# A change to a kernel

A Trainium2 kernel in raw Bass. Each change is traced through the code before it is run; then its result is given, and at the end why.

## The inputs

From the reference program:

~~~python
D_MODEL = 1024
BATCH = 1
SEQ = 512
DEPTH = 2
N_MIXERS = 2
N_SUBLAYERS = 3
ATTN_HEADS = 8
ATTN_HEAD_DIM = D_MODEL // (2 * ATTN_HEADS)
ATTN_V_DIM = 2 * ATTN_HEAD_DIM
Q_BLOCK = 128
NUM_BUCKETS = 32
MAX_DISTANCE = 128
HGRN_EXPAND = 128
HGRN_HEADS = D_MODEL // HGRN_EXPAND
HGRN_FORGET_DIM = HGRN_HEADS * HGRN_EXPAND
HGRN_HEAD_V = D_MODEL // HGRN_HEADS
HGRN_CHUNK = 64
D_FF = 2816
N_ATTN_LAYERS = (DEPTH + 1) // 2
N_HGRN_LAYERS = DEPTH // 2
EPS = 1e-6
DEPTH_2 = 1
GLA_HEADS = 4
GLA_DK = 48
GLA_DV = 96
GLA_GATE_RANK = 16
GLA_GATE_NORM = 16.0
GLA_CHUNK = 64
DSA_HEADS = 6
DSA_DH = 64
IDX_HEADS = 4
IDX_DIM = 32
TOPK_MAX = 256
QUERY_BLOCK = 128
POOL_GROUPS = 4
POOL_GC = 64
POOL_WINDOWS = (2, 4, 8, 16)
REL_BUCKETS = 32
REL_MAX_DIST = 128
GLA_W = GLA_HEADS * GLA_DV
DSA_W = DSA_HEADS * DSA_DH
POOL_W = POOL_GROUPS * POOL_GC
D_MIX = GLA_W + DSA_W + POOL_W
IN_COLS = sum(IN_SIZES)
_drawn_inputs = setup_inputs
def setup_inputs(seed=0):
    out = dict(first_inputs(seed))
    for name, value in second_inputs(seed + 1).items():
        if name != "x":
            out[name + "_2"] = value
    return out
def setup_inputs(seed=0):
    import zlib
    import numpy as np
    out = dict(_drawn_inputs(seed))
    spreads = {}
    factors = {'norm_g': 4.046,
     'attn_q_gain': 8.0,
     'attn_k_gain': 8.0,
     'attn_subln_gain': 8.0,
     'hgrn_out_gain': 25.08,
     'gla_gate_b_2': 18.137,
     'gla_norm_g_2': 22.685,
     'rel_bias_2': 64.0,
     'pool_scale_2': 18.654,
     'norm_g_2': 3.616,
     'gla_gate_w2_2': 3.954}
    for name, (base, spread) in spreads.items():
        noise = np.random.default_rng([zlib.crc32(name.encode()), seed]).standard_normal(out[name].shape)
        drawn = base * np.exp(spread * noise) if base else spread * noise
        out[name] = jnp.asarray(drawn.astype(out[name].dtype))
    for name, factor in factors.items():
        out[name] = (out[name] * factor).astype(out[name].dtype)
    return out
~~~

## The kernel

This version passes the check below. Parts that the changes do not touch are left out, as marked.

~~~python
from contextlib import ExitStack
import concourse.bass as bass
from concourse import mybir
P = 128
T = 512
D = 1024
KD = D // P
TT = T // P
FF = 2816
KF = FF // P
KH = KF // 2
SLOT = KH * P
# ... lines 13 to 63 left out
FIRST = {}
# ... lines 65 to 67 left out
    FIRST[_name] = _at
# ... lines 69 to 77 left out
        self.eng, self.own, self.count, self.last, self.i, self.per = eng, own, {}, None, None, {}
    def __call__(self, ins, sem=None):
        sem = sem or self.own
        ins.then_inc(sem, 1)
        self.count[sem.name] = self.count.get(sem.name, 0) + 1
        self.last = sem
# ... lines 84 to 88 left out
    def settle(self):
        if self.last is not None:
            self.eng.wait_ge(self.last, self.value(self.last))
# ... lines 92 to 105 left out
def program(nc, x, c, ada_w, ada_b, norm_g, ffn_w_in, ffn_w_down, attn_w_qkv, attn_w_o, attn_q_gain,
# ... lines 107 to 110 left out
    with ctx:
        def sb(name, shape, dt=F32, where=ctx):
            return where.enter_context(nc.sbuf_tensor(name, shape, dt))
        def sem(name):
            return ctx.enter_context(nc.semaphore(name))
        xT = sb("xT", [P, KD, T])
# ... lines 117 to 123 left out
        ident = sb("ident", [P, P])
        ones = sb("ones", [P, P])
        halves = sb("halves", [P, P])
        rows = sb("rows", [P, 2, P])
        cols = sb("cols", [P, 2, P])
        mod = sb("mod", [P, 18 * KD])
        cact = sb("cact", [P, KD])
        scale_col = sb("scale_col", [P, KD])
        gate_col = sb("gate_col", [P, KD])
        small = sb("small", [P, 64])
        sumsq = sb("sumsq", [P, T])
        sq = sb("sq", [P, T])
        rstd = sb("rstd", [P, T])
        lnt = sb("lnt", [P, T])
        tmp = sb("tmp", [P, 4, T])
# ... lines 139 to 145 left out
        x_rows = sb("x_rows", [P, TT, D], F32, ph)
# ... lines 147 to 210 left out
        B = [ctx.enter_context(nc.psum_tensor(f"bank{i}", [P, T], F32)) for i in range(8)]
# ... lines 212 to 237 left out
        sq_ready = sem("sq_ready")
        sum_ready = sem("sum_ready")
        rms_ps = sem("rms_ps")
        rstd_ready = sem("rstd_ready")
# ... lines 242 to 313 left out
        pl_d = sem("pl_d")
        pl_y = sem("pl_y")
        pl_o = sem("pl_o")
        ki_in = sem("ki_in")
        ix_k = sem("ix_k")
# ... lines 319 to 325 stand in the diff
        C_C, C_HG, C_LB, C_SUB, C_PS, C_QG, C_KG, C_GB, C_GN, C_AB = 64, 72, 80, 88, 89, 91, 92, 93, 95, 96
        L_EPS, L_ONE, L_NLAM, L_ZERO = 0, 1, 2, 3
        eps_c, one_c, nlam_c = small[:, 0:1], small[:, 1:2], small[:, 2:3]
        lb_c, lb1_c = small[:, 8:16], small[:, 16:24]
        subg_c = small[:, 3:4]
        qg_c = small[:, 4:5]
# ... lines 332 to 346 left out
        def landings(n):
            total = 0
            for m in range(n % 4, n + 1, 4):
                if m >= FIRST["OUT"]:
                    total += 2
                elif m >= FIRST["P2"]:
                    total += len(SECOND[m - FIRST["P2"]][2])
# ... lines 354 to 361 stand in the diff
            pool.wait_ge(ada_used, plus(i, 8, 8 * (q - 1) + kk - 3 if 8 * (q - 2) + kk >= 4 else 8))
            pool.dma_start(ada[:, kk % 4, :], ada_v[l, kk, :, col]).then_inc(ada_landed[kk % 4], 16)
        def ada_loads(pool, q0, parts):
            with pool.Fori(0, parts) as i:
                for kk in range(8):
                    load_ada(pool, q0, kk, q0 // 9, bass.ds(plus(i, D, (q0 % 9) * D), D), i)
# ... lines 368 to 379 left out
        def sibling(h, v, side):
            nb = T >> (v + 1)
            half = totals(h, v).rearrange("p (b two) -> p b two", two=2)[:, :, side:side + 1]
            return half.broadcast_to((P, nb, 1 << v))
# ... lines 384 to 404 left out
        HALVED = {FIRST[name] + 2: m for m, name in enumerate(NEXT)}
        HALF = KD * P // 2
        def first_half_hi(act, line, m):
            n = FIRST[NEXT[m]] + 2
            act.wait_ge(landed[n % 4], landings(n))
            act.wait_ge(half_used, m + 1)
            line(nc.scalar.activation(w_hi[:, n % 2, 0:HALF], raw[:, n % 4, 0:HALF], ACT.Copy), half_hi)
        def first_half_lo(dve, line, m):
            n = FIRST[NEXT[m]] + 2
# ... lines 414 to 424 left out
        def split_hi(act, line, n, i=None):
# ... lines 426 to 429 left out
            if n in HALVED:
                act.wait_ge(used, n - 1)
                line(nc.scalar.activation(w_hi[:, n % 2, HALF:KD * P], raw[:, n % 4, HALF:KD * P], ACT.Copy), hi_ready)
# ... lines 433 to 436 left out
            if k == 9:
                line(nc.scalar.activation(w_hi[0:GV, n % 2, 0:GH * P], raw[0:GV, n % 4, 0:GH * P], ACT.Copy))
                line(nc.scalar.activation(w_hi[:, n % 2, GH * P:9 * P], raw[:, n % 4, GH * P:9 * P], ACT.Copy), hi_ready)
            else:
                line(nc.scalar.activation(w_hi[:, n % 2, 0:k * P], raw[:, n % 4, 0:k * P], ACT.Copy), hi_ready)
        def split_lo(dve, line, n, i=None):
# ... lines 443 to 458 left out
        def residual_dve(dve, line, n, j, i=None):
            jj = plus(i, 2, j)
            dve.wait_ge(used, plus(i, 4, n + 1))
            bank = B[j % 2]
            xj = xT[:, bass.ds(jj, 1), :].rearrange("p a n -> p (a n)") if i is not None else xT[:, j, :]
# ... lines 464 to 469 stand in the diff
                return
            dve.wait_ge(sq_ready, line.value(x_ready))
            line(nc.vector.tensor_tensor(sumsq[:, :], sumsq[:, :], sq[:, :], ALU.add), sum_ready)
        def residual_act(act, line, n, count, j, i=None):
# ... lines 474 to 478 left out
            xj = xT[:, bass.ds(jj, 1), :].rearrange("p a n -> p (a n)") if i is not None else xT[:, j, :]
            line(nc.scalar.activation(sq[:, :], xj, ACT.Square), sq_ready)
# ... lines 481 to 495 left out
        def product_pair(pe, m, banks):
            n = FIRST[NEXT[m]]
# ... lines 498 to 513 left out
        def product_part(pe, n, bank, part, waits=None):
            for k in range(4 * part, 4 * part + 4):
# ... lines 516 to 520 left out
                nc.tensor.matmul(bank[:, :], wh, xh, start=(k == 0), stop=False)
                nc.tensor.matmul(bank[:, :], wh, xl, start=False, stop=False)
                last = nc.tensor.matmul(bank[:, :], wl, xh, start=False, stop=(k == KD - 1))
            if part == 1:
                last.then_inc(used, 1)
        def product_rows(pe, n, bank, width=P, waits=None):
# ... lines 527 to 529 left out
            for t in range(TT):
                o = bank[:, t * width:(t + 1) * width]
# ... lines 532 to 539 left out
        def norm_pe(pe, m):
            pe.wait_ge(sum_ready, (KD - 1) * (m + 1))
            nc.tensor.matmul(B[5][:, :], ones[:, :], sumsq[:, :], start=True, stop=False)
            pe.wait_ge(sq_ready, KD * (m + 1))
            nc.tensor.matmul(B[5][:, :], ones[:, :], sq[:, :], start=False, stop=True).then_inc(rms_ps, 1)
        def norm_act(act, line, m, after):
            if m == 0:
                nc.scalar.preload_act_table_set("natural_log_exp_and_others")
            act.wait_ge(rms_ps, m + 1)
# ... lines 549 to 556 stand in the diff
                line(nc.scalar.activation(h_hi[:, j, :], tmp[:, j % 4, :], ACT.Identity, bias=shift), hhi_ready)
                if j == 5:
                    first_half_hi(act, line, m)
            if after:
                nc.scalar.preload_act_table(after)
        def norm_dve(dve, line, m):
            if m < 6:
                line(nc.vector.tensor_scalar(scale_col[:, :], mod[:, 24 * m + 8:24 * m + 16], 1.0, None, ALU.add))
                if m:
                    line(nc.vector.tensor_scalar(gate_col[:, :], mod[:, 24 * m + 16:24 * m + 24],
                                                 1.0 if m % 3 == 1 else 0.5, None, ALU.mult))
                line.settle()
                line(nc.vector.tensor_tensor(scale_col[:, :], scale_col[:, :], cols[:, 0, 8 * m:8 * m + 8], ALU.mult))
            else:
                line(nc.vector.tensor_copy(scale_col[:, :], cols[:, 0, 8 * m:8 * m + 8]))
                line(nc.vector.memset(gate_col[:, :], 1.0))
            dve.wait_ge(rms_ps, m + 1)
# ... lines 574 to 581 stand in the diff
                line(nc.vector.scalar_tensor_tensor(out=h_lo[:, j, :], in0=tmp[:, j % 4, :], scalar=shift,
                                                    in1=h_hi[:, j, :].bitcast(F32), op0=ALU.add,
                                                    op1=ALU.subtract), h_ready)
            for j in range(KD):
                if j >= 4:
                    dve.wait_ge(h_ready, KD * m + j - 3)
                line(nc.vector.scalar_tensor_tensor(out=tmp[:, j % 4, :], in0=xT[:, j, :],
                                                    scalar=scale_col[:, j:j + 1], in1=rstd[:, :],
                                                    op0=ALU.mult, op1=ALU.mult), t_ready)
                if j:
                    lower(j - 1)
            lower(KD - 1)
            first_half_lo(dve, line, m)
        NORM_OF = {"F0": 0, "QKV": 1, "F1": 2, "F2": 3, "HIN": 4, "F3": 5, "P2": 6}
        RES_OF = {"F0": 1, "WO": 2, "F1": 3, "F2": 4, "HO": 5, "F3": 6, "OUT": 7}
        def ffn_pe(pe, name, fidx, q0, parts):
            n0 = FIRST[name]
# ... lines 599 to 608 left out
            up(n0, None, 0, parts > 0)
            if parts:
                with pe.Fori(0, parts - 1) as i:
                    up(n0 + 4, i, 1, True)
            k = max(parts, 1)
# ... lines 614 to 617 left out
            with pe.Fori(0, KD // 2) as i:
                for s in range(2):
                    pe.wait_ge(x_ready, plus(i, 2, xb + s - 1))
                    bank = B[s][:, :]
                    for b in range(2):
                        n = n0 + UP + 2 * s + b
                        pe.wait_ge(lo_ready, plus(i, 4, n + 1))
                        for k in range(KH):
                            f = b * KH + k
                            wh, wl = w_hi[:, n % 2, k * P:(k + 1) * P], w_lo[:, n % 2, k * P:(k + 1) * P]
                            nc.tensor.matmul(bank, wh, g_hi[:, f, :], start=(f == 0), stop=False)
                            nc.tensor.matmul(bank, wh, g_lo[:, f, :], start=False, stop=False)
                            last = nc.tensor.matmul(bank, wl, g_hi[:, f, :], start=False, stop=(f == KF - 1))
                        last.then_inc(used, 1)
        def ada_pe(pe, q, i=None):
            pe.wait_ge(ada_used, plus(i, 8, 8 * q))
            for j in range(KD):
                col = B[4][:, bass.ds(plus(i, 8, 8 * q + j), 1)] if i is not None else B[4][:, 8 * q + j:8 * q + j + 1]
                last = nc.tensor.matmul(col, ada_sum[:, j * P:(j + 1) * P], ones[:, 0:1], start=True, stop=True)
# ... lines 637 to 651 left out
        def bias_act(act, line, h):
            act.wait_ge(bias_ps, h + 1)
            line(nc.scalar.activation(bias_rep(h)[:, 0:T], B[4 + h % 2][:, :], ACT.Copy), bias_sb)
        def bias_tails_act(act, line):
            for g in range(4):
                h0, n = 4 * g, 4 if g < 3 else 2
                rep = bias_rep0[:, h0:h0 + n, T:640] if h0 < HEADS else bias_rep1[:, h0 - HEADS:h0 - HEADS + n, T:640]
                line(nc.scalar.activation(rep, B[g][:, 0:n * P].rearrange("p (h n) -> p h n", n=P), ACT.Copy), bias_sb)
        def ada_first_pe(pe, kk):
            pe.wait_ge(first_landed[kk], 16)
            for half in range(2):
                last = nc.tensor.matmul(B[6 + half][0:1, :], cact[:, kk:kk + 1],
                                        first_tile(0, kk)[:, half * T:(half + 1) * T],
# ... lines 665 to 667 left out
        def ada_row_act(act, line):
            act.wait_ge(row_ps, 1)
            for half in range(2):
                line(nc.scalar.activation(tmp[0:1, half, :], B[6 + half][0:1, :], ACT.Copy), row_sb)
# ... lines 672 to 678 left out
        def ada_dve(dve, line, q, kk, i=None):
# ... lines 680 to 693 left out
        def ada_take(dve, line, q0, parts):
            dve.wait_ge(ada_done, q0 + parts)
            a, b = 8 * q0, 8 * (q0 + parts)
            m = min(b, P)
            if a < m:
                line(nc.vector.tensor_tensor(mod[:, a:m], B[4][:, a:m], cols[:, 1, a:m], ALU.add))
            if b > P:
                line(nc.vector.tensor_tensor(mod[:, P:b], B[4][:, P:b], cols[:, 0, C_AB:C_AB + b - P], ALU.add))
            line.settle()
        def ffn_act(act, line, name, fidx, parts):
            n0 = FIRST[name]
            def up(n, i, m):
                for s in range(2):
# ... lines 707 to 713 left out
                    line(nc.scalar.activation(sq[:, :], B[2 * s][:, :], ACT.Silu), silu_ready)
                    act.wait_ge(gt_ready, plus(i, 2, f0 + 1))
                    fi = g_hi[:, bass.ds(plus(i, 2, 2 * m + s), 1), :].rearrange("p a n -> p (a n)")
                    line(nc.scalar.activation(fi, tmp[:, s, :], ACT.Copy), ghi_ready)
# ... lines 718 to 727 left out
            line.loop(0, KD // 2 - 1, lambda i: down(n0 + UP, i, 0), ((hi_ready, 4), (sq_ready, 2)))
            down(n0 + UP + 4 * (KD // 2 - 1), None, KD // 2 - 1)
        def ffn_dve(dve, line, name, fidx, q0, parts):
            n0 = FIRST[name]
            def up(n, i, m, with_ada):
                for s in range(2):
# ... lines 734 to 742 left out
                    line(nc.vector.tensor_tensor(tmp[:, s, :], sq[:, :], B[2 * s + 1][:, :], ALU.mult), gt_ready)
# ... lines 744 to 752 left out
            up(n0, None, 0, parts > 0)
            line.loop(1, parts, lambda i: up(n0 + 4, i, 1, True), per + ((ada_used, 8),))
            k = max(parts, 1)
            line.loop(k, KF // 2 - 1, lambda i: up(n0 + 4 * k, i, k, False), per)
            up(n0 + 4 * (KF // 2 - 1), None, KF // 2 - 1, False)
            if parts:
                ada_take(dve, line, q0, parts)
# ... lines 760 to 766 left out
            line.loop(0, KD // 2 - 1, lambda i: down(n0 + UP, i, 0), ((lo_ready, 4), (x_ready, 2), (sum_ready, 2)))
            down(n0 + UP + 4 * (KD // 2 - 1), None, KD // 2 - 1)
        def back_pe(pe, name, ybase, tiles, rows_of=None, pair=None, by_tile=False):
            xb = KD * RES_OF[name]
            for j in range(KD):
# ... lines 772 to 777 left out
                xs = [tuple(half[0:(rows_of[k] if rows_of else P)] for half in (pair or y_pair)(k)) for k in range(tiles)]
                product(pe, FIRST[name] + j, B[j % 2][:, :], xs, waits=(y_ready, ybase) if by_tile and j == 0 else None,
                        rows_of=rows_of)
        def back_act(act, line, name):
            for j in range(KD):
# ... lines 783 to 788 stand in the diff
                    split_lo(dve, line, FIRST[name] + j + 1)
                residual_dve(dve, line, FIRST[name] + j, j)
        def score_bank(u, comps, cc):
            return B[3 + cc] if comps == 2 else B[2 + u % 2]
        def rows_pe(pe, base, heads, comps, q_of, k_of, v_of, o_rows, ready, extra):
            n = heads * TT
            at = at1 if comps == 2 else at2
            def step(u):
# ... lines 797 to 808 left out
                if 2 <= u < n + 2:
# ... lines 810 to 814 left out
                    for k in range(i + 1):
                        last = nc.tensor.transpose(B[5][:, k * P:(k + 1) * P],
                                                   a_of(comps)[:, m % 3, 0, k * P:(k + 1) * P], ident[:, :])
# ... lines 818 to 838 left out
        def m_col(u, cc):
            return small[:, 24 + 2 * (u % 3) + cc:25 + 2 * (u % 3) + cc]
        def l_col(u, cc):
            return small[:, 32 + 2 * (u % 3) + cc:33 + 2 * (u % 3) + cc]
        def rows_dve(dve, line, base, heads, comps, extra):
            s_t = a_of(comps)
            n = heads * TT
            def maxima(u):
# ... lines 847 to 851 left out
                for cc in range(comps):
                    if comps == 2:
                        bias = toep1[:, h, T - w:T]
                        line(nc.vector.tensor_tensor_reduce(out=s_t[:, u % 3, cc, 0:w],
                                                            in0=score_bank(u, comps, cc)[:, 0:w],
                                                            in1=bias, scale=1.0, scalar=LOW, op0=ALU.add, op1=ALU.max,
                                                            accum_out=m_col(u, cc)))
                    else:
                        bias = toepr[:, h % 3, T - w:T]
                        if i == 0:
                            dve.wait_ge(toep_sw[h % 3], 16 * (h // 3 + 1))
                        line(nc.vector.scalar_tensor_tensor(out=s_t[:, u % 3, 0, 0:w],
                                                            in0=score_bank(u, comps, cc)[:, 0:w],
                                                            scalar=HD ** -0.5, in1=bias, op0=ALU.mult, op1=ALU.add))
                        line.settle()
                        line(nc.vector.tensor_tensor_reduce(out=s_t[:, u % 3, 0, 0:w], in0=s_t[:, u % 3, 0, 0:w],
                                                            in1=chosen(i), scale=1.0, scalar=LOW, op0=ALU.add,
# ... lines 869 to 871 left out
                line(nc.vector.tensor_scalar(small[:, c0:c0 + comps], small[:, c0:c0 + comps], -1.0, None,
# ... lines 873 to 899 left out
        def rows_act(act, line, base, pv_base, heads, comps, extra):
# ... lines 901 to 903 left out
            def step(u):
                if u < n:
# ... lines 906 to 908 left out
                    for cc in range(comps):
                        line(nc.scalar.activation(s_t[:, u % 3, cc, 0:w], s_t[:, u % 3, cc, 0:w], ACT.Exp,
                                                  bias=m_col(u, cc), accum_out=l_col(u, cc)),
# ... lines 912 to 941 left out
        def head_out_dve(dve, line, m, osb, gain, ors, y, gate=None, y1=None):
# ... lines 943 to 967 left out
        def attention_pe(pe):
            n0 = FIRST["QKV"]
            def sums(h):
# ... lines 971 to 973 left out
                nc.tensor.matmul(B[7][:, :], ones[:, :], osq1[:, :], start=True, stop=True).then_inc(o_ss, 1)
            def aux(b):
# ... lines 976 to 978 left out
                if b % 3 < 2:
                    nc.tensor.matmul(B[2][:, :], halves[:, :], sq[:, :], start=True, stop=True).then_inc(headss, 1)
# ... lines 981 to 1074 left out
        def product_quarter(pe, n, bank, part, waits=None):
# ... lines 1076 to 1086 left out
        def hgrn_pe(pe):
# ... lines 1088 to 1115 left out
            def sums(h):
# ... lines 1117 to 1119 left out
                nc.tensor.matmul(B[7][:, :], ones[:, :], sq[:, :], start=True, stop=True).then_inc(o_ss, 1)
# ... lines 1121 to 1283 left out
        def hgrn_dve(dve, line):
# ... lines 1285 to 1335 left out
            def scaled(h):
# ... lines 1337 to 1416 left out
        def y_act(act, line, m):
            y_made(act, m)
            if m == 0:
                act.wait_ge(used, FIRST["OUT"])
# ... lines 1421 to 1427 left out
        def out_part(pe, j, ms):
            n = FIRST["OUT"] + j
            if ms[0] == 0:
# ... lines 1431 to 1433 left out
                else:
                    pe.wait_ge(x_ready, KD * RES_OF["OUT"] + j - 1)
# ... lines 1436 to 1489 left out
        def second_pe(pe):
# ... lines 1491 to 1539 left out
            def state_in(t):
# ... lines 1541 to 1546 left out
                for ch in range(7):
                    r0, bank = 64 * (ch % 2), B[5 + 2 * (ch % 2)]
# ... lines 1549 to 1554 left out
            def gla_scores(h):
                t, r = divmod(h, 2)
                rows_ = slice(64 * r, 64 * r + GK)
# ... lines 1558 to 1562 left out
                for c_ in range(TT):
                    s = slice(c_ * P, (c_ + 1) * P)
                    last = t_.matmul(B[2][:, s], z["gk"][rows_, t, s], z["gq"][rows_, t, s], start=True, stop=True)
                last.then_inc(gl_A, 1)
            def gla_out(h):
                t, r = divmod(h, 2)
                rows_ = slice(64 * r, 64 * r + GK)
# ... lines 1570 to 1573 left out
                for c_ in range(TT):
                    s = slice(c_ * P, (c_ + 1) * P)
# ... lines 1576 to 1583 left out
            def gla_sum(h):
# ... lines 1585 to 1588 left out
                t_.matmul(B[7][:, :], ones[0:GV, :], sq[0:GV, :], start=True, stop=True).then_inc(o_ss, 1)
# ... lines 1590 to 1596 left out
            step = rows_pe(pe, U2, DH, 1,
# ... lines 1598 to 1600 left out
                           lambda h: slice(64 * (h % 2), 64 * (h % 2) + 64), ready, ())
# ... lines 1602 to 1638 left out
                    if u == 2:
                        pe.wait_ge(gl_s, 2)
                    step(u)
            for j in range(2):
# ... lines 1643 to 1650 stand in the diff
            def evict(b):
                kind, t, _ = SECOND[b]
                act.wait_ge(used, n0 + b + 1)
                if kind in NATURAL:
# ... lines 1655 to 1661 left out
                    line(s_.activation(tmp[:, m % 2, :], B[b % 2][:, :], ACT.Copy), epi_free)
# ... lines 1663 to 1666 left out
                line(s_.activation(dst, B[b % 2][:, :], ACT.Copy), epi_free)
            def value_out(kind, t):
                act.wait_ge(vt_ps, turned_at((kind, t)))
                line(s_.activation(z[kind][:, :, t * P:(t + 1) * P],
                                   B[4][:, :].rearrange("p (t n) -> p t n", n=P), ACT.Copy), vt_out)
            def mix_weights():
                act.wait_ge(vt_ps, turned_at("wi"))
                line(s_.activation(z["wi"][:, :, :],
                                   B[4][:, 0:32 * TT].rearrange("p (t n) -> p t n", n=32)[:, :, 16:16 + IH],
                                   ACT.Copy, scale=IH ** -0.5), vt_out)
            def decay_log():
                for t in range(2):
                    act.wait_ge(gl_u, t + 1)
                    line(s_.activation(tmp[:, 2 + t, :], tmp[:, 2 + t, :], ACT.Exp))
                    line.settle()
                    line(s_.activation(tmp[:, 2 + t, :], tmp[:, 2 + t, :], ACT.Ln, bias=one_c), gl_l)
            def relu(n):
# ... lines 1684 to 1687 left out
                line(s_.activation(work[:, 4 + n % 2, 0:(i + 1) * P], B[2 + n % 2][:, 0:(i + 1) * P], ACT.Relu,
                                   scale=32.0 ** -0.5), ix_r)
# ... lines 1690 to 1694 left out
            def decays(t):
# ... lines 1696 to 1702 left out
                line(s_.activation(gE[:, 0, :], bt, ACT.Exp, scale=-1.0 / 16))
                line(s_.activation(gE[:, 1, :], bt, ACT.Exp, scale=1.0 / 16))
                for ch in range(8):
                    s = slice(64 * ch, 64 * ch + 64)
                    line(s_.activation(gE[:, 2, s], tmp[:, 2 + t, s], ACT.Exp, scale=1.0 / 16,
                                       bias=gend[:, t, ch:ch + 1]), gl_e if ch == 7 else None)
            def keys_out(t):
                act.wait_ge(vt_ps, turned_at("k%d" % t))
                line(s_.activation(work[:, 2 + t, :], B[4][:, :], ACT.Copy), vt_out)
            def gla_scores(h):
# ... lines 1713 to 1715 left out
                line(s_.activation(at2[:, h % 2, :], B[2][:, :], ACT.Copy), gl_a)
            def gla_out(h):
# ... lines 1718 to 1721 left out
                line(s_.activation(o2[0:GV, h % 2, :], B[6][0:GV, :], ACT.Copy))
                line(s_.activation(sq[0:GV, :], B[6][0:GV, :], ACT.Square), o_sq)
            def gla_scale(h):
# ... lines 1725 to 1727 left out
                line(s_.activation(lnt[0:GV, :], B[7][0:GV, :], ACT.Ln, bias=eps_c[0:GV], scale=1.0 / GV))
                line.settle()
                line(s_.activation(rstd[0:GV, :], lnt[0:GV, :], ACT.Exp, scale=-0.5), o_rs)
            def out_pair(h):
# ... lines 1732 to 1734 left out
                line(s_.activation(z["dq"][:, h // 2, :], B[6][:, :], ACT.Copy), o_sq)
# ... lines 1736 to 1984 left out
        def _(sp):
            sp.dma_start(x_rows[:, :, :], x[0].rearrange("(t p) d -> p t d", p=P)).then_inc(setup2, 16)
            def slot(n, k):
                return raw[:, n % 4, 0:k * P].rearrange("p (k n) -> p k n", n=P)
            def load(n, src, i=None, k=KD):
                if n >= 4 or i is not None:
                    sp.wait_ge(lo_ready, plus(i, 4, n - 3))
                sp.dma_start(slot(n, k), src).then_inc(landed[n % 4], 16)
            for kk in range(KD):
                for q in range(2):
                    sp.dma_start(first_tile(q, kk), ada_v[0, kk, :, q * D:(q + 1) * D])\
                        .then_inc(first_landed[8 * q + kk], 16)
            def feed_forward(name, l, s, q0, parts):
                n0 = FIRST[name]
# ... lines 1999 to 2006 left out
                if parts > k:
                    with sp.Fori(0, parts - k) as i:
                        up(n0 + 4 * k, i, k, True)
                    k = parts
                with sp.Fori(0, KF // 2 - k) as i:
                    up(n0 + 4 * k, i, k, False)
                with sp.Fori(0, KD // 2) as i:
                    for b in range(4):
                        load(n0 + UP + b, down_v[l, s, b % 2, :, :, bass.ds(plus(i, 2 * P, (b // 2) * P), P)], i, KH)
            def plain(name, view, count, width=None):
                with sp.Fori(0, count // 4) as i:
                    for b in range(4):
                        load(FIRST[name] + b, view[:, :, bass.ds(plus(i, 4 * P, b * P), P)], i)
            feed_forward(*FFN[0])
            with sp.Fori(0, 2) as i:
                for b in range(12):
                    sp.wait_ge(lo_ready, plus(i, 12, FIRST["QKV"] + b - 3))
                    sp.dma_start(slot(b, KD), qkv_v[0][:, :, bass.ds(plus(i, 4 * P, (b % 3) * D + (b // 3) * P), P)])\
# ... lines 2025 to 2028 left out
            for b, (kind, j) in enumerate(HORDER):
                col = HCOL[kind] * D + j * P
                load(FIRST["HIN"] + b, hin_v[0][:, :, col:col + P])
# ... lines 2032 to 2034 left out
            for b, (kind, t, pieces) in enumerate(SECOND):
                n = FIRST["P2"] + b
                sp.wait_ge(lo_ready, n - 3)
                for m, (col, width, at) in enumerate(pieces):
                    sp.dma_start(slot(n, KD)[:, :, at:at + width],
                                 in2_v[0][:, :, col:col + width]).then_inc(landed[n % 4], 16)
            for j in range(KD):
                n = FIRST["OUT"] + j
                sp.wait_ge(lo_ready, n - 3)
                sp.dma_start(slot(n, 9)[0:GV, 0:GH, :],
                             w_out_2[0, 0:GH * GV, j * P:(j + 1) * P].rearrange("(k p) n -> p k n", p=GV))\
                    .then_inc(landed[n % 4], 16)
                sp.dma_start(slot(n, 9)[:, GH:9, :],
# ... lines 2048 to 2057 stand in the diff
            g = nc.gpsimd
            line(g.memset(ident[:, :], 0.0))
            line.settle()
            line(g.affine_select(out=ident[:, :], in_=ident[:, :], compare_op=ALU.not_equal, fill=1.0, base=0,
                                 pattern=[[-1, P]], channel_multiplier=1), ident_ready)
# ... lines 2063 to 2088 left out
            for kk in range(KD):
                load_ada(pool, 2, kk, 0, slice(2 * D, 3 * D))
# ... lines 2091 to 2093 left out
            pool.wait_ge(used, FIRST["P2"])
            second_pool(pool, line)
        @block.scalar
        def _(act):
# ... lines 2098 to 2114 left out
            def square(j):
                act.wait_ge(x_ready, j + 1)
                if j:
                    act.wait_ge(sum_ready, j)
                line(s.activation(sq[:, :], xT[:, j, :], ACT.Square), sq_ready)
# ... lines 2120 to 2122 left out
            line(s.activation(cact[:, :], cols[:, 0, C_C:C_C + 8], ACT.Silu), cact_ready)
# ... lines 2124 to 2127 left out
            line(s.activation(small[:, 44:46], small[:, 42:44], ACT.Exp), cact_ready)
            line(s.activation(small[:, 48:56], small[:, 8:16], ACT.Exp), cact_ready)
# ... lines 2130 to 2136 left out
            norm_act(act, line, 0, ACT.Silu)
            act.wait_ge(bias_out, 16 * HEADS)
            ffn_act(act, line, "F0", 0, 7)
            norm_act(act, line, 1, None)
# ... lines 2141 to 2143 left out
            norm_act(act, line, 2, ACT.Silu)
            ffn_act(act, line, "F1", 1, 9)
            norm_act(act, line, 3, ACT.Silu)
            ffn_act(act, line, "F2", 2, 0)
            norm_act(act, line, 4, None)
            act.dma_start(masks[:, :, :], level_masks.rearrange("p (l t) -> p l t", t=P)).then_inc(toep_in, 16)
            hgrn_act(act, line)
            back_act(act, line, "HO")
            norm_act(act, line, 5, ACT.Silu)
            ffn_act(act, line, "F3", 3, 0)
# ... lines 2154 to 2166 stand in the diff
            v = nc.vector
            line(v.memset(rows[:, :, :], 0.0))
            line(v.memset(table[:, :], NEG))
            line.settle()
            line(v.memset(small[:, :], 0.0), const_ready)
            line(v.memset(ones[:, :], 1.0))
            line(v.memset(halves[:, :], 0.0))
            line(v.memset(sumsq[:, :], 0.0))
# ... lines 2175 to 2177 left out
            line(v.memset(small[:, 0:1], EPS))
            line(v.memset(small[:, 1:2], 1.0))
            line(v.memset(small[:, 7:8], 0.0), const_ready)
            line.settle()
            def take_x(j):
                dve.wait_ge(x_turned, j + 1)
                line(v.tensor_copy(xT[:, j, :], B[j % 4][:, :]), x_ready)
            def add_square(j):
                if j == KD - 1:
                    return
                dve.wait_ge(sq_ready, j + 1)
                line(v.tensor_tensor(sumsq[:, :], sumsq[:, :], sq[:, :], ALU.add), sum_ready)
# ... lines 2190 to 2195 left out
            line(v.tensor_copy(cols[:, :, :], B[7][:, 0:2 * P].rearrange("p (a n) -> p a n", n=P)), cols_ready)
# ... lines 2197 to 2204 left out
            line(v.tensor_tensor(lb_c, cols[:, 0, C_LB:C_LB + 8], cols[:, 0, C_LB:C_LB + 8], ALU.subtract))
            line(v.tensor_scalar(qg_c, cols[:, 0, C_QG:C_QG + 1], HD ** -0.5, None, ALU.mult))
            line(v.tensor_scalar(subg_c, cols[:, 0, C_SUB:C_SUB + 1], 1.0 - LAMBDA_INIT, None, ALU.mult))
            for col in (41, 46):
                line(v.memset(small[:, col:col + 1], 0.0), g_ready)
# ... lines 2210 to 2212 left out
            line(v.tensor_reduce(small[:, 42:44], lnt[:, 0:2 * HD].rearrange("p (a n) -> p a n", n=HD), AX_X, ALU.add))
            line.settle()
            line(v.memset(small[:, 47:48], 0.0), cols_ready)
# ... lines 2216 to 2220 left out
            line(v.tensor_tensor(small[:, 56:57], small[:, 45:46], small[:, 44:45], ALU.subtract))
            line(v.reciprocal(small[:, 16:24], small[:, 48:56]))
            line.settle()
            line(v.tensor_scalar(nlam_c, small[:, 56:57], LAMBDA_INIT, None, ALU.subtract))
            line(v.tensor_tensor(small[:, 48:56], small[:, 48:56], small[:, 16:24], ALU.mult))
            line.settle()
            line(v.tensor_tensor(lb_c, small[:, 48:56], small[:, 48:56], ALU.subtract))
            line.settle()
            line(v.tensor_scalar(lb1_c, lb_c, -1.0, 1.0, ALU.mult, ALU.add))
# ... lines 2230 to 2234 left out
            norm_dve(dve, line, 0)
            ffn_dve(dve, line, "F0", 0, 2, 7)
            norm_dve(dve, line, 1)
            attention_dve(dve, line)
            back_dve(dve, line, "WO")
            norm_dve(dve, line, 2)
            ffn_dve(dve, line, "F1", 1, 9, 9)
            norm_dve(dve, line, 3)
            ffn_dve(dve, line, "F2", 2, 0, 0)
            norm_dve(dve, line, 4)
            hgrn_dve(dve, line)
            back_dve(dve, line, "HO")
            norm_dve(dve, line, 5)
            ffn_dve(dve, line, "F3", 3, 0, 0)
# ... lines 2249 to 2258 stand in the diff
            pe.wait_ge(ident_ready, 1)
            pe.wait_ge(setup2, 16)
            def turn_x(j):
                if j >= 4:
                    pe.wait_ge(x_ready, j - 3)
                for tt in range(TT):
                    last = t.transpose(B[j % 4][:, tt * P:(tt + 1) * P], x_rows[:, tt, j * P:(j + 1) * P], ident[:, :])
# ... lines 2266 to 2270 left out
            t.transpose(B[7][:, 0:P], rows[:, 0, :], ident[:, :])
            t.transpose(B[7][:, P:2 * P], rows[:, 1, :], ident[:, :]).then_inc(turned, 1)
# ... lines 2273 to 2283 left out
            norm_pe(pe, 0)
# ... lines 2285 to 2287 left out
            norm_pe(pe, 1)
            attention_pe(pe)
            back_pe(pe, "WO", HEADS, KD, None, lambda k: (y1_hi[:, k, :], y1_lo[:, k, :]))
            norm_pe(pe, 2)
            ffn_pe(pe, "F1", 1, 9, 9)
            norm_pe(pe, 3)
            ffn_pe(pe, "F2", 2, 0, 0)
            norm_pe(pe, 4)
            hgrn_pe(pe)
            back_pe(pe, "HO", HEADS + 1, KD, None, lambda k: (yh_hi[:, k, :], yh_lo[:, k, :]), True)
            norm_pe(pe, 5)
# ... lines 2299 to 2313 stand in the diff
    dist = 511 - np.arange(640)
    d = np.maximum(dist, 0)
    large = 16 + (np.log(np.maximum(d, 1).astype(np.float32) / 16) / math.log(128 / 16) * 16).astype(np.int32)
    bucket = np.where(d < 16, d, np.minimum(large, 31))
    bucket = np.where(dist < 0, 32, bucket)
    return (np.arange(33)[:, None] == bucket[None, :]).astype(np.float32)
def halving_masks():
# ... lines 2321 to 2323 left out
    for v in range(7):
        half = 1 << v
        m[:, v, :] = (s // (2 * half) == t // (2 * half)) & (s % (2 * half) < half) & (t % (2 * half) >= half)
# ... lines 2327 to 2340 left out
def kernel(**inputs):
# ... lines 2342 to 2352 left out
    args.append(nc.dram_tensor("out_0", (1, T, D), F32, kind="ExternalOutput").ap())
# ... lines 2354 to 2356 left out
~~~

## The check

Each version is built for the chip and then run in the instruction-level simulator with its race detector on. The run must end, and the outputs must be finite and agree with the reference within bounds. A version can fail by a data race, a semaphore race, a deadlock, NaN or inf, wrong values, a read of memory that it has not written, or a refusal by the build. The simulator fills memory that was never written with NaN and refuses most reads of bytes that still belong to an earlier tile.

## Change 1, to the kernel above

~~~diff
--- before.py
+++ after.py
@@ -319,7 +319,10 @@
         toep_sw = [sem(f"toep_sw{i}") for i in range(3)]
         fin_t = sem("fin_t")
         fin_ps = sem("fin_ps")
-        fin_sb = sem("fin_sb")
+        fin_cp = sem("fin_cp")
+        fin_sum = sem("fin_sum")
+        fin_even = sem("fin_even")
+        fin_odd = sem("fin_odd")
         out_done = [sem(f"out_done{i}") for i in range(2)]
         def norm_col(i, j):
             return cols[:, 0, 8 * i + j:8 * i + j + 1]
@@ -354,8 +357,62 @@
                 else:
                     total += 1
             return 16 * total
-        def tmp_out(t):
-            return tmp[:, 2 * (t % 2):2 * (t % 2) + 2, :]
+        FIN = ((0, 4), (4, 7), (7, 8))
+        def token_rstd(t):
+            return small[:, 60 + t:61 + t]
+        def final_gain_dve(dve, line, j):
+            line.settle()
+            if j >= 2:
+                dve.wait_ge(fin_ps, j - 1)
+            line(nc.vector.tensor_scalar(tmp[:, j % 2, :], xT[:, j, :], cols[:, 0, 56 + j:57 + j], None, ALU.mult), fin_t)
+        def final_turn(pe, j):
+            pe.wait_ge(fin_t, j + 1)
+            if j >= 2:
+                pe.wait_ge(fin_cp, j - 1)
+            for t in range(TT):
+                s = slice(t * P, (t + 1) * P)
+                last = nc.tensor.transpose(B[2 + j % 2][:, s], tmp[:, j % 2, s], ident[:, :])
+            last.then_inc(fin_ps, 1)
+        def final_copy_act(act, line, j):
+            act.wait_ge(fin_ps, j + 1)
+            line(nc.scalar.activation(x_rows[:, :, j * P:(j + 1) * P],
+                                      B[2 + j % 2][:, :].rearrange("p (t n) -> p t n", n=P), ACT.Copy), fin_cp)
+        def final_pe(pe):
+            final_turn(pe, KD - 2)
+            pe.wait_ge(sum_ready, (KD - 1) * 8)
+            for t in range(TT):
+                nc.tensor.matmul(B[5][:, t:t + 1], sumsq[:, t * P:(t + 1) * P], ones[:, 0:1], start=True, stop=True)
+            pe.wait_ge(sq_ready, KD * 8)
+            for t in range(TT):
+                last = nc.tensor.matmul(B[5][:, TT + t:TT + t + 1], sq[:, t * P:(t + 1) * P], ones[:, 0:1],
+                                        start=True, stop=True)
+            last.then_inc(rms_ps, 1)
+            final_turn(pe, KD - 1)
+        def final_source(t, a, b):
+            if b == KD:
+                return B[2 + (KD - 1) % 2][:, t * P:(t + 1) * P]
+            return x_rows[:, t, a * P:b * P]
+        def final_act(act, line):
+            act.wait_ge(fin_sum, 1)
+            line(nc.scalar.activation(small[:, 60:64], small[:, 60:64], ACT.Ln, bias=eps_c, scale=1.0 / D))
+            line.settle()
+            line(nc.scalar.activation(small[:, 60:64], small[:, 60:64], ACT.Exp, scale=-0.5), rstd_ready)
+            line.settle()
+            act.wait_ge(fin_ps, KD)
+            for t in (0, 2):
+                for a, b in FIN:
+                    line(nc.scalar.activation(x_rows[:, t, a * P:b * P], final_source(t, a, b), ACT.Copy,
+                                              scale=token_rstd(t)), fin_even)
+        def final_dve(dve, line):
+            dve.wait_ge(rms_ps, 8)
+            line(nc.vector.tensor_tensor(small[:, 60:64], B[5][:, 0:TT], B[5][:, TT:2 * TT], ALU.add), fin_sum)
+            dve.wait_ge(rstd_ready, 8)
+            dve.wait_ge(fin_cp, KD - 1)
+            dve.wait_ge(fin_ps, KD)
+            for t in (1, 3):
+                for a, b in FIN:
+                    line(nc.vector.tensor_scalar(x_rows[:, t, a * P:b * P], final_source(t, a, b), token_rstd(t), None,
+                                                 ALU.mult), fin_odd)
         def first_tile(q, kk):
             return ada_first[:, 8 * q + kk, :]
         def load_ada(pool, q, kk, l, col, i=None):
@@ -464,6 +521,8 @@
             gc = gate_col[:, bass.ds(jj, 1)] if i is not None else gate_col[:, j:j + 1]
             line(nc.vector.scalar_tensor_tensor(out=xj, in0=bank[:, :], scalar=gc, in1=xj,
                                                 op0=ALU.mult, op1=ALU.add), x_ready)
+            if n >= FIRST["OUT"]:
+                final_gain_dve(dve, line, j)
             if j == KD - 1:
                 split_lo(dve, line, n + 2)
                 line.settle()
@@ -549,8 +608,6 @@
             line(nc.scalar.activation(lnt[:, :], B[5][:, :], ACT.Ln, bias=eps_c, scale=1.0 / D))
             line.settle()
             line(nc.scalar.activation(rstd[:, :], lnt[:, :], ACT.Exp, scale=-0.5), rstd_ready)
-            if m == 7:
-                return
             for j in range(KD):
                 act.wait_ge(t_ready, KD * m + j + 1)
                 shift = mod[:, 24 * m + j:24 * m + j + 1] if m < 6 else small[:, 7:8]
@@ -574,8 +631,6 @@
             line(nc.vector.memset(sumsq[:, :], 0.0))
             line.settle()
             dve.wait_ge(rstd_ready, m + 1)
-            if m == 7:
-                return
             def lower(j):
                 dve.wait_ge(hhi_ready, KD * m + j + 1)
                 shift = mod[:, 24 * m + j:24 * m + j + 1] if m < 6 else small[:, 7:8]
@@ -783,6 +838,8 @@
                 if j or name != "OUT":
                     split_hi(act, line, FIRST[name] + j + 1)
                 residual_act(act, line, FIRST[name] + j, KD * RES_OF[name] + j + 1, j)
+                if name == "OUT" and j:
+                    final_copy_act(act, line, j - 1)
         def back_dve(dve, line, name):
             for j in range(KD):
                 if j or name != "OUT":
@@ -1643,8 +1700,11 @@
                 out_part(pe, j, (4, 5))
             for j in range(2):
                 out_part(pe, j, (6, 7, 8))
+            final_turn(pe, 0)
             for j in range(2, KD):
                 out_part(pe, j, tuple(range(9)))
+                if j < KD - 1:
+                    final_turn(pe, j - 1)
         def second_act(act, line):
             s_ = nc.scalar
             n0 = FIRST["P2"]
@@ -2048,10 +2108,13 @@
                              w_out_2[0, GH * GV:, j * P:(j + 1) * P].rearrange("(k p) n -> p k n", p=P))\
                     .then_inc(landed[n % 4], 16)
             for t in range(TT):
-                sp.wait_ge(fin_sb, 2 * (t + 1))
-                sp.dma_start(out[0, t * P:(t + 1) * P, :], tmp_out(t)).then_inc(out_done[t % 2], 16)
-            for i in range(2):
-                sp.wait_ge(out_done[i], 16 * TT // 2)
+                scaled = fin_odd if t % 2 else fin_even
+                for half, parts in ((0, 1), (1, 3)):
+                    sp.wait_ge(scaled, 3 * (t // 2) + parts)
+                    cs = slice(half * T, (half + 1) * T)
+                    sp.dma_start(out[0, t * P:(t + 1) * P, cs], x_rows[:, t, cs]).then_inc(out_done[half], 16)
+            for half in range(2):
+                sp.wait_ge(out_done[half], 16 * TT)
         @block.gpsimd
         def _(pool):
             line = Line(pool, pool_own)
@@ -2154,13 +2217,7 @@
             norm_act(act, line, 6, None)
             second_act(act, line)
             back_act(act, line, "OUT")
-            norm_act(act, line, 7, None)
-            for t in range(TT):
-                act.wait_ge(fin_ps, t + 1)
-                if t >= 2:
-                    act.wait_ge(out_done[t % 2], 16 * (t // 2))
-                for hf in range(2):
-                    line(s.activation(tmp[:, 2 * (t % 2) + hf, :], B[2 * (t % 2) + hf][:, :], ACT.Copy), fin_sb)
+            final_act(act, line)
         @block.vector
         def _(dve):
             line = Line(dve, dve_own)
@@ -2249,10 +2306,7 @@
             norm_dve(dve, line, 6)
             second_dve(dve, line)
             back_dve(dve, line, "OUT")
-            norm_dve(dve, line, 7)
-            for j in range(KD):
-                line(v.scalar_tensor_tensor(out=xT[:, j, :], in0=xT[:, j, :], scalar=scale_col[:, j:j + 1],
-                                            in1=rstd[:, :], op0=ALU.mult, op1=ALU.mult), fin_t)
+            final_dve(dve, line)
         @block.tensor
         def _(pe):
             t = nc.tensor
@@ -2299,15 +2353,7 @@
             ffn_pe(pe, "F3", 3, 0, 0)
             norm_pe(pe, 6)
             second_pe(pe)
-            norm_pe(pe, 7)
-            pe.wait_ge(fin_t, KD)
-            for tt in range(TT):
-                if tt >= 2:
-                    pe.wait_ge(fin_sb, 2 * (tt - 1))
-                for j in range(KD):
-                    last = t.transpose(B[2 * (tt % 2) + j // 4][:, (j % 4) * P:(j % 4 + 1) * P],
-                                       xT[:, j, tt * P:(tt + 1) * P], ident[:, :])
-                last.then_inc(fin_ps, 1)
+            final_pe(pe)
 def bucket_table():
     import math
     import numpy as np
~~~

### Trace

1. Hunks in order.
 - Semaphores: `fin_sb` goes; `fin_cp`, `fin_sum`, `fin_even`, `fin_odd` arrive.
 - New helpers: a gain pass into `tmp[:, j % 2, :]`, turns into `B[2 + j % 2]`, copies into `x_rows`, token sums in `B[5]` columns 0 to 7, a rstd in `small[:, 60:64]`, and a final scale on ACT and DVE.
 - `residual_dve` calls `final_gain_dve` for n >= FIRST["OUT"].
 - `norm_act` and `norm_dve` lose `if m == 7: return`.
 - `back_act` calls `final_copy_act(j - 1)` for OUT.
 - `second_pe` gains turns 0 to 5.
 - The output DMA reads `x_rows` in halves.
 - The ACT, DVE and PE tails become `final_act`, `final_dve`, `final_pe`.

2. Could the turns deadlock? PE order is out_part 0 and 1, turn 0, out_part 2, turn 1, up to out_part 6, turn 5, out_part 7; then `final_pe` does turn 6, the sums, turn 7.
 - DVE gain j waits `fin_ps >= j - 1`. Gain 2 needs turn 0, which needs only `fin_t >= 1` from gain 0. Gain 5 needs turn 3, and gain 7 needs turn 5.
 - Turn j waits `fin_cp >= j - 1`. Turn 2 needs copy 0, made in ACT iteration 1 after `residual_act` 1, which needs out_part 1. Turn 5 needs copies 0 to 3, made by iteration 4, and out_parts 4 to 6 already precede turn 5. Turn 7 needs copies 0 to 5, made by iteration 6.
 - Copy 6 in iteration 7 waits `fin_ps >= 7`, which turn 6 supplies.
 - Each split for weight OUT+j is made in iteration j-1, before the turn that follows out_part j.
 The printed waits contain no cycle.

3. Are `tmp` and the turn banks reused safely? Gain j overwrites slot j % 2 only after `fin_ps >= j - 1`, so turn j-2 has read it. `line.settle()` before the gain waits for the `x_ready` increment of the residual, so `xT[:, j, :]` is complete. Turn j overwrites its bank after copies 0 to j-2. Both reuses are covered.

4. Are the sums ready? `pe.wait_ge(sum_ready, (KD - 1) * 8)` is 56, and `sq_ready` is awaited at 64; these equal the removed `norm_pe(pe, 7)` values. Each matmul takes a 128 by 128 slice as stationary and `ones[:, 0:1]` as moving, giving one column of token sums. Eight single matmuls with `start=True` share `B[5]`. The Trainium skill's PSUM page says that first_mm clears bits and not data, and none of these columns accumulates again, so all eight keep their values. Columns 0 to 3 hold chunks 0 to 6; columns 4 to 7 hold chunk 7.

5. Are the operands of the combining add legal? The line is `nc.vector.tensor_tensor(small[:, 60:64], B[5][:, 0:TT], B[5][:, TT:2 * TT], ALU.add)`. `B` is made by `nc.psum_tensor(f"bank{i}", [P, T], F32)`, so in0 and in1 are both PSUM tensors. The Trainium skill's PSUM page states that a VectorE instruction may take at most one tensor input from PSUM; given two, trn2 reads the second as zeros and reports no error. The exceptions are pointer scalars and the match pairs; this is neither, since in1 is a [128, 4] tensor.
 The other printed two-tensor DVE lines keep to one PSUM input: `sq` times `B[2 * s + 1]`, `score_bank` with `bias`, `bank` with `xj`, and `B[4]` with `cols`. This is a finding.

6. What follows if the add runs as the chip runs it? The chunk 7 sum, 128 of 1024 channels, is dropped. With chunks of similar energy the mean square is low by about one eighth, and rstd is high by a factor near sqrt(8/7) = 1.07. Every output would be about 7 percent too large. So this line is either refused as an illegal operand pair or gives finite wrong values; only machinery that ignores the rule gives the intended sum.

7. Is `small[:, 60:64]` otherwise ordered? DVE writes it after `rms_ps >= 8`. ACT waits `fin_sum >= 1`, runs Ln, settles, then runs Exp into `rstd_ready`. Norms 0 to 6 leave that count at 7, so DVE's wait for 8 is met by this Exp alone. ACT settles again before using the column as its scale. Apart from the opening memset of the whole tile, printed uses of `small` reach column 56. The chain holds.

8. Does ACT's final scale see its own copies? `final_act` has no `fin_cp` wait. The last copy is issued before Ln, and the PSUM page calls ScalarE's queue strict FIFO, which by itself is issue order. The two settles wait on completion of Ln and Exp, both later on that queue; whether this covers a copy with another semaphore is not spelled out, though later completion on an in-order pipeline makes it likely. DVE has `fin_cp >= 7` and `fin_ps >= 8`, so its reads are explicitly covered.

9. Do ACT and DVE meet in one bank? For (7, 8), `final_source` returns `B[3][:, t * P:(t + 1) * P]`. ACT reads it for t = 0 and 2, DVE for t = 1 and 3, and no wait stands between them. Both start on `rstd_ready` and `fin_ps`, and both reach that part third. The PSUM page says that reads by ScalarE and VectorE on one bank and quadrant collide even at disjoint columns. This is a second fault, possible rather than certain, because it needs overlap in time and a detector that counts two reads.

10. Is `x_rows` free at the end? It is allocated with `where=ph`, and the lines that close or reuse `ph` are left out, so overlap with the second mixer's buffers cannot be settled here.

11. Does the output store count correctly? For t = 0 the waits on `fin_even` are 1 and 3; for t = 2 they are 4 and 6, and `fin_odd` has the same values for t = 1 and 3. Part 1 covers columns 0 to 511, the first half exactly. Each `out_done[half]` receives four increments of 16, matching 64.

12. Weighing: the add with two PSUM inputs is on every schedule's path and breaks a stated operand rule. If the builder checks it, the refusal comes before any simulated cycle; wrong values are the next possibility, then the collision of step 9. Synchronisation otherwise looks sound. The forecast is a refusal at the build, with some chance that the operand pair goes unchecked.

Verdict before the run: the build refuses it (chance of passing: 23 in 100).

### Result

The version was refused by the build.

~~~text
AssertionError: tensor_tensor: in0 and in1 cannot both be in PSUM; an instruction reads at most one non-scalar input from PSUM (copy one to SBUF first)
  line 2400, in kernel: program(nc, *args)
  line 2221, in program: @block.vector
  line 2309, in _: final_dve(dve, line)
  line 408, in final_dve: line(nc.vector.tensor_tensor(small[:, 60:64], B[5][:, 0:TT], B[5][:, TT:2 * TT], ALU.add), fin_sum)
~~~

## Trying a fix

Step 5 found it: `final_dve` passes `B[5][:, 0:TT]` as in0 and `B[5][:, TT:2 * TT]` as in1 of one `tensor_tensor`, both in PSUM. One must pass through SBUF first. `small[:, 60:64]`, already the destination, can hold it. No other printed two-tensor Vector line has this slip.

~~~diff
--- before.py
+++ after.py
@@ -406,5 +406,7 @@
         def final_dve(dve, line):
             dve.wait_ge(rms_ps, 8)
-            line(nc.vector.tensor_tensor(small[:, 60:64], B[5][:, 0:TT], B[5][:, TT:2 * TT], ALU.add), fin_sum)
+            line(nc.vector.tensor_copy(small[:, 60:64], B[5][:, 0:TT]))
+            line.settle()
+            line(nc.vector.tensor_tensor(small[:, 60:64], small[:, 60:64], B[5][:, TT:2 * TT], ALU.add), fin_sum)
             dve.wait_ge(rstd_ready, 8)
             dve.wait_ge(fin_cp, KD - 1)
~~~

The add now has one SBUF and one PSUM input, and `line.settle()` orders it after the copy. Only the add increments `fin_sum`, so its count stays 1 and ACT cannot read the copied half sum. No memory is added. Two risks stay open: ACT and DVE may read `B[3]` together in the last part, and `x_rows` may share space with a buffer in the left-out lines. A pass is more likely than either. Chance of passing: 77 in 100.

The patched version failed with a data race.

~~~text
PsumBankConflict: PSUM bank conflict (core 0): DVE READ(bank3) and the earlier Activation READ(bank3) both use PSUM bank 3, partitions 0-31, and nothing orders them: the earlier instruction is Activation instruction #1225 and engine DVE is only synchronized with Activation instructions through #1222. Two engines may not access one 2048-byte PSUM bank within the same 32-partition quadrant at the same time, reads included and whether or not their bytes overlap (here partitions 0-127 on Activation and 0-127 on DVE): the bank is one single-ported RAM per partition and the hardware does not arbitrate. On trn2 the NEFF runs to completion and NRT reports TRAINIUM_NC_ERROR_TYPE_PSUM_COLLISION (NRT_EXEC_COMPLETED_WITH_ERR, code 1004), a colliding read can return corrupted data and a colliding Activation or DVE write is mostly dropped; measured for every pairing of a PE write, an Activation read or write and a DVE read or write in one block, clean across quadrants and across banks. Order the two with a semaphore wait, or put them on different banks. (neuron-cc's scheduler fences such pairs, in
~~~

### A second try, on top of the first

The first fault is gone: the build accepts the add, and the fault of step 9, which it hid, now shows. `final_source` returns bank 3 for part (7, 8) in both tails. Activation #1222 is likely the Exp that DVE awaits through `rstd_ready`; parts (0, 4) and (4, 7) of t = 0 would be #1223 and #1224, and its `B[3]` read #1225. DVE's read for t = 1 waits for none of them. The message is cut after "such pairs, in". As the message puts it, a repair can order the reads or separate the banks. Turning odd tokens of chunk 7 into `B[0]` leaves both tails concurrent. `B[0]` is free then: turn 7 waits `fin_t >= 8`, after DVE's residual 6, the last printed reader of that bank.

~~~diff
--- before.py
+++ after.py
@@ -366,4 +366,6 @@
                 dve.wait_ge(fin_ps, j - 1)
             line(nc.vector.tensor_scalar(tmp[:, j % 2, :], xT[:, j, :], cols[:, 0, 56 + j:57 + j], None, ALU.mult), fin_t)
+        def final_bank(j, t):
+            return B[0] if j == KD - 1 and t % 2 else B[2 + j % 2]
         def final_turn(pe, j):
             pe.wait_ge(fin_t, j + 1)
@@ -372,5 +374,5 @@
             for t in range(TT):
                 s = slice(t * P, (t + 1) * P)
-                last = nc.tensor.transpose(B[2 + j % 2][:, s], tmp[:, j % 2, s], ident[:, :])
+                last = nc.tensor.transpose(final_bank(j, t)[:, s], tmp[:, j % 2, s], ident[:, :])
             last.then_inc(fin_ps, 1)
         def final_copy_act(act, line, j):
@@ -391,5 +393,5 @@
         def final_source(t, a, b):
             if b == KD:
-                return B[2 + (KD - 1) % 2][:, t * P:(t + 1) * P]
+                return final_bank(KD - 1, t)[:, t * P:(t + 1) * P]
             return x_rows[:, t, a * P:b * P]
         def final_act(act, line):
~~~

ACT now reads only `B[3]` for t = 0 and 2, and DVE only `B[0]` for t = 1 and 3. The last transpose still raises `fin_ps` to 8, after both banks are written in queue order, so no count changes. The new risk is an earlier use of `B[0]` left unordered, which the wait on `fin_t` makes unlikely. The output stores and values have yet to be checked in full, but steps 7 and 11 hold. Chance of passing: 88 in 100.

The patched version passed the check.

The pass confirms both cures together; the patched version was not run on a chip. The add has one PSUM input, and ACT and DVE read `B[3]` and `B[0]` apart, so both faults are cured rather than silenced. The token sums, in-place scaling and shared tails are kept, at the price of one small copy and one settle on DVE. The `B[0]` turn adds no wait. That no left-out line uses `B[0]` in a way that conflicts with it rests on the check, not on the printed code.

## Why change 1 failed

The deciding rule is that a VectorE instruction takes at most one non-scalar tensor input from PSUM; the builder's message and the PSUM page of the Trainium skill both state it. Before the change, `norm_pe(pe, 7)` accumulated `sumsq` and `sq` into one PSUM result, so no such add existed.

The first try's run showed a second fault, which has its own rule: ACT and DVE may not access one PSUM bank within the same 32-partition quadrant unless something orders them, reads included. In the removed tail only ACT read the turned banks.

On a chip. The build refuses this version, so no program exists and nothing reaches a chip.

The trace in hindsight. Step 5 decided the refusal, by finding the memory of both operands from the declaration of `B`. The result settles the doubt left in steps 6 and 12: the builder does check the pair.

Step 9 holds as well, and the first try's run bore it out. The detector did count two reads, and it asked only whether anything orders them, not whether they overlapped in time. The first try left that fault in place although the trace had named it.

Step 2 is wrong in one detail that decides nothing: `if j or name != "OUT":` skips iteration 0 for OUT, so the split for weight OUT+1 is not made in that iteration.

Step 8 leaned on likely in-order completion for ACT's own copies. The patched version adds no `fin_cp` wait in `final_act`, and the check accepts it. Step 10 rested on left-out lines; the check of the patched version found no fault in the use of `x_rows`.

To carry over. When a change replaces accumulation in PSUM by separate partial results that VectorE combines, check where each tensor input of the combining instruction lives: at most one may be in PSUM. When it shares accesses to PSUM between ACT and DVE, reads included, keep the two engines in different banks or different 32-partition quadrants, or order them.
